# A change to a kernel

A Trainium2 kernel in Tile. Each change is traced through the code before it is run; then its result is given, and at the end why.

## The inputs

From the reference program:

~~~python
D_MODEL = 1024
BATCH = 1
SEQ = 2048
DEPTH = 1
HEAD_DIM = 64
D_MIX = D_MODEL
D_SB = D_MIX // 2
SB_HEADS = D_SB // HEAD_DIM
D_CONV = D_MIX // 4
CONV_GROUPS = D_CONV // HEAD_DIM
CONV_WIDTH = 3
D_POOL = D_MIX - D_SB - D_CONV
POOL_WINDOWS = (2, 4, 8, 16)
POOL_GROUPS = len(POOL_WINDOWS)
POOL_GROUP_DIM = D_POOL // POOL_GROUPS
D_IN = 3 * D_SB + 3 * D_CONV + D_POOL
SPLITS = (D_SB, 2 * D_SB, 3 * D_SB, 3 * D_SB + D_CONV, 3 * D_SB + 2 * D_CONV, 3 * D_SB + 3 * D_CONV)
D_FF = 4 * D_MODEL
Q_BLOCK = 128
DEEPNORM_ALPHA = (2 * DEPTH) ** 0.25
DEEPNORM_BETA = (8 * DEPTH) ** -0.25
LN_EPS = 1e-5
RMS_EPS = 1e-6
kernel_name = "hybrid_sb_attn_shortconv_pool_deepnorm"
_drawn_inputs = setup_inputs
def setup_inputs(seed: int = 0) -> dict:
    key = jax.random.key(seed)
    ks = jax.random.split(key, 16)
    f32 = jnp.float32
    x = jax.random.normal(ks[0], (BATCH, SEQ, D_MODEL), f32)
    w_in = jax.random.normal(ks[1], (DEPTH, D_MODEL, D_IN), f32) * D_MODEL ** -0.5
    conv_w = jax.random.normal(ks[2], (DEPTH, CONV_WIDTH, D_CONV), f32) * CONV_WIDTH ** -0.5
    pool_w = jax.random.normal(ks[3], (DEPTH, POOL_GROUPS, POOL_GROUP_DIM, POOL_GROUP_DIM), f32) * POOL_GROUP_DIM ** -0.5
    pool_scale = 1.0 + 0.1 * jax.random.normal(ks[4], (DEPTH, D_POOL), f32)
    mix_norm_g = 1.0 + 0.02 * jax.random.normal(ks[5], (DEPTH, D_MIX), f32)
    w_o = jax.random.normal(ks[6], (DEPTH, D_MIX, D_MODEL), f32) * (D_MIX ** -0.5) * DEEPNORM_BETA
    ln1_g = 1.0 + 0.02 * jax.random.normal(ks[7], (DEPTH, D_MODEL), f32)
    ln1_b = 0.02 * jax.random.normal(ks[8], (DEPTH, D_MODEL), f32)
    w_up = jax.random.normal(ks[9], (DEPTH, D_MODEL, D_FF), f32) * D_MODEL ** -0.5
    w_down = jax.random.normal(ks[10], (DEPTH, D_FF, D_MODEL), f32) * (D_FF ** -0.5) * DEEPNORM_BETA
    ln2_g = 1.0 + 0.02 * jax.random.normal(ks[11], (DEPTH, D_MODEL), f32)
    ln2_b = 0.02 * jax.random.normal(ks[12], (DEPTH, D_MODEL), f32)
    return {"x": x, "w_in": w_in, "conv_w": conv_w, "pool_w": pool_w,
            "pool_scale": pool_scale, "mix_norm_g": mix_norm_g, "w_o": w_o,
            "ln1_g": ln1_g, "ln1_b": ln1_b, "w_up": w_up, "w_down": w_down,
            "ln2_g": ln2_g, "ln2_b": ln2_b}
def setup_inputs(seed=0):
    import zlib
    import numpy as np
    out = dict(_drawn_inputs(seed))
    spreads = {}
    factors = {'mix_norm_g': 5.837, 'ln1_g': 2.741, 'ln1_b': 2.841, 'ln2_g': 2.829, 'ln2_b': 2.887}
    for name, (base, spread) in spreads.items():
        noise = np.random.default_rng([zlib.crc32(name.encode()), seed]).standard_normal(out[name].shape)
        drawn = base * np.exp(spread * noise) if base else spread * noise
        out[name] = __import__('jax').numpy.asarray(drawn.astype(out[name].dtype))
    for name, factor in factors.items():
        out[name] = (out[name] * factor).astype(out[name].dtype)
    return out
~~~

## The kernel

This version passes the check below.

~~~python
from contextlib import ExitStack
import heapq
import numpy as np
import concourse.bass as bass
import concourse.tile as tile
from concourse import mybir
from concourse.masks import make_identity
F = mybir.dt.float32
R = mybir.dt.float32r
AF = mybir.ActivationFunctionType
ALU = mybir.AluOpType
ENG = mybir.EngineType
PSUM = bass.MemoryType.PSUM
DRAM = bass.MemoryType.DRAM
P = 128
S = 2048
D = 1024
DFF = 4096
CH = 512
NC = S // CH
HEADS = 8
HD = 64
ND = D // P
HALF = 1024
NT = HALF // P
ALPHA = 2.0 ** 0.25
LN_EPS = 1e-5
RMS_EPS = 1e-6
WINDOWS = (2, 4, 8, 16)
MM = 0.22
FILL = (8, 8, 7, 7)
class Pace:
    def __init__(self):
        self.now, self.seq, self.heap = 0.0, 0, []
    def after(self, delay, fn):
        heapq.heappush(self.heap, (self.now + delay, self.seq, fn))
        self.seq += 1
    def step(self, dt):
        self.now += dt
        while self.heap and self.heap[0][0] <= self.now:
            heapq.heappop(self.heap)[2]()
    def flush(self):
        while self.heap:
            self.step(0.2)
class Kernel:
    def __init__(self, nc, tc, A, out):
        self.nc, self.tc, self.A, self.out = nc, tc, A, out
        self.pace = Pace()
        self.done = set()
        self.extra_busy = False
    def build(self):
        nc, tc = self.nc, self.tc
        with ExitStack() as ctx:
            const = ctx.enter_context(tc.tile_pool(name="const", bufs=1))
            dram = ctx.enter_context(tc.tile_pool(name="dram", bufs=1, space=DRAM))
            nc.scalar.preload_act_table_set("natural_log_exp_and_others")
            self.ident = const.tile([P, P], F, name="ident")
            make_identity(nc, self.ident)
            self.eps_ln = const.tile([P, 1], F, name="eps_ln")
            nc.vector.memset(self.eps_ln, LN_EPS)
            self.eps_rms = const.tile([P, 1], F, name="eps_rms")
            nc.vector.memset(self.eps_rms, RMS_EPS)
            def scratch(shape, name, n):
                return [[dram.tile(shape, F, name=f"{name}{c}_{i}") for i in range(n)] for c in range(NC)]
            self.qscr = scratch([2, HD, CH], "qscr", HEADS)
            self.kscr = scratch([2, HD, CH], "kscr", HEADS)
            self.vscr = scratch([4, P, 4, P], "vscr", 2)
            self.mscr = scratch([P, CH], "mscr", ND)
            self.x1scr = scratch([P, D], "x1scr", 4)
            self.tscr = scratch([P, 4, ND, P], "tscr", 2)
            with ExitStack() as c1:
                self.mixers(c1)
            with ExitStack() as c2:
                self.feed_forward(c2)
    def hi(self, dst, src, scale=None):
        if scale is None:
            self.nc.scalar.copy(dst, src)
        else:
            self.nc.scalar.activation(dst, src, AF.Identity, scale=scale)
    def lo(self, dst, src, hi, scale=None, eng=None):
        eng = eng or self.nc.vector
        if scale is None:
            eng.tensor_tensor(dst, src, hi.bitcast(F), ALU.subtract)
        else:
            eng.scalar_tensor_tensor(dst, src, scale, hi.bitcast(F), ALU.mult, ALU.subtract)
    def rsqrt(self, pool, var, eps, eps_t, shape, tag):
        nc = self.nc
        y = pool.tile(shape, F, name=f"{tag}y", tag=f"{tag}y", bufs=1)
        t = pool.tile(shape, F, name=f"{tag}t", tag=f"{tag}t", bufs=1)
        def first():
            nc.scalar.activation(y, var, AF.Ln, bias=eps_t)
            nc.scalar.activation(y, y, AF.Exp, scale=-0.5)
            nc.scalar.activation(t, y, AF.Square)
        def second():
            nc.vector.scalar_tensor_tensor(t, var, eps, t, ALU.add, ALU.mult)
            nc.vector.tensor_scalar(t, t, -0.5, 1.5, ALU.mult, ALU.add)
        return y, t, first, second
    def bcast(self, pool, name):
        t = pool.tile([P, D], F, name=name)
        self.nc.sync.dma_start(t, self.A[name].partition_broadcast(P))
        return t
    def layer_norm(self, pool, t, g, b, eng, then=None):
        nc = self.nc
        st = pool.tile([P, 2, 6], F, name="st", tag="st", bufs=2)
        mv = pool.tile([P, 2], F, name="mv", tag="mv", bufs=2)
        y, n, first, second = self.rsqrt(pool, mv[:, 1:2], LN_EPS, self.eps_ln, [P, 1], "ln")
        def stats():
            for i in range(2):
                nc.vector.bn_stats(st[:, i, :], t[:, i * 512:(i + 1) * 512])
            nc.vector.bn_aggr(mv, st)
        def apply():
            second()
            nc.vector.tensor_tensor(y, y, n, ALU.mult)
            nc.vector.tensor_scalar(t, t, mv[:, 0:1], y, ALU.subtract, ALU.mult)
            eng.tensor_tensor(t, t, g, ALU.mult)
            eng.tensor_tensor(t, t, b, ALU.add)
            if then:
                then()
        if then is None:
            stats()
            first()
            apply()
        else:
            stats()
            self.pace.after(1.5, first)
            self.pace.after(3.0, apply)
    def extra(self, fn):
        if self.extra_busy:
            self.pace.after(0.4, lambda: self.extra(fn))
            return
        self.extra_busy = True
        def free():
            self.extra_busy = False
        fn(self.ppd.tile([P, CH], F, name="dn", tag="dn", bufs=2), free)
    def mm(self, out, lhsT, rhs, start, stop):
        self.nc.tensor.matmul(out, lhsT, rhs, start=start, stop=stop)
    def mixers(self, ctx):
        nc, tc, A = self.nc, self.tc, self.A
        self.pa = p = ctx.enter_context(tc.tile_pool(name="att", bufs=1, reuse_waits="tile"))
        self.ppa = ctx.enter_context(tc.tile_pool(name="attps", bufs=1, space=PSUM, reuse_waits="tile"))
        self.ppd = ctx.enter_context(tc.tile_pool(name="denseps", bufs=1, space=PSUM, reuse_waits="tile"))
        self.blk = p.tile([P, P], F, name="blk")
        nc.vector.memset(self.blk, 0.0)
        nc.vector.memset(self.blk[0:HD, 0:HD], 1.0 / HD)
        nc.vector.memset(self.blk[HD:P, HD:P], 1.0 / HD)
        self.gain = p.tile([P, ND], F, name="gain")
        nc.sync.dma_start(self.gain, A["mix_g"])
        with tc.manual_schedule(engines={ENG.PE, ENG.Activation, ENG.DVE, ENG.Pool}):
            fill = self.dense()
            def pull(n):
                for _ in range(n):
                    if next(fill, None) is None:
                        self.pace.step(MM)
            def need(keys):
                tries = 0
                while not all(k in self.done for k in keys):
                    pull(1)
                    tries += 1
                    assert tries < 100000
            for n in self.attention(need):
                pull(n)
            for worked in fill:
                if not worked:
                    self.pace.step(MM)
            self.pace.flush()
    def rms(self, m, j, c, pool, who):
        nc, pace = self.nc, self.pace
        sq = pool.tile([P, CH], F, name=f"sq{who}")
        def square():
            nc.gpsimd.tensor_tensor(sq, m, m, ALU.mult)
            pace.after(2.5, lambda: self.extra(product))
        def product(ps, free):
            self.mm(ps, self.blk, sq, True, True)
            y, t, first, second = self.rsqrt(pool, ps, RMS_EPS, self.eps_rms, [P, CH], f"rms{who[0]}")
            def rest():
                second()
                free()
                nc.vector.scalar_tensor_tensor(y, m, self.gain[:, j:j + 1], y, ALU.mult, ALU.mult)
                nc.vector.tensor_tensor(y, y, t, ALU.mult)
                nc.sync.dma_start(self.mscr[c][j], y)
                self.done.add(("mix", c, j))
            pace.after(0.9, first)
            pace.after(2.7, rest)
        square()
    def dense(self):
        nc, tc, A, pace = self.nc, self.tc, self.A, self.pace
        with ExitStack() as ctx:
            pd = ctx.enter_context(tc.tile_pool(name="dense", bufs=1, reuse_waits="tile"))
            cw = pd.tile([P, 2, 3], F, name="cw")
            nc.sync.dma_start(cw, A["conv_w"])
            psc = pd.tile([P, 2], F, name="psc")
            nc.sync.dma_start(psc, A["pool_scale"])
            rcount = pd.tile([P, 2, 16], F, name="rcount")
            nc.sync.dma_start(rcount, A["rcount"])
            pw = []
            for i in range(2):
                w = pd.tile([P, P], F, name=f"pw{i}")
                nc.vector.memset(w, 0.0)
                nc.sync.dma_start(w[0:HD, 0:HD], A["pool_w"][2 * i])
                nc.sync.dma_start(w[HD:P, HD:P], A["pool_w"][2 * i + 1])
                pw.append(w)
            ucar = pd.tile([P, 2, 2], F, name="ucar")
            nc.vector.memset(ucar, 0.0)
            pcar = pd.tile([P, 2, 15], F, name="pcar")
            nc.vector.memset(pcar, 0.0)
            self.d = dict(pd=pd, cw=cw, psc=psc, rcount=rcount, pw=pw, ucar=ucar, pcar=pcar)
            groups = []
            for cs in ((0, 1), (2, 3)):
                for g in range(2):
                    groups += [("k", 2 + g, cs), ("q", g, cs), ("v", 4 + g, cs)]
            for c in range(NC):
                groups += [("c", 7, (c,)), ("h", 8, (c,)), ("b", 6, (c,)), ("p", 9, (c,))]
            loads = [0, 1, 2, 3, 0, 1, 2, 3]
            last = {}
            seq = []
            for gi, (kind, _, cs) in enumerate(groups):
                for c in cs:
                    lx = c if kind in "kqv" else 4 + c
                    last[lx] = (gi, c)
                    seq.append(lx)
            weights, xs = {}, {}
            def load_w(gi, urgent=False):
                src = A["w_in"][groups[gi][1]]
                hi, lo = [], []
                for half in range(2):
                    raw = pd.tile([P, 4, 256], F, name="wraw", tag="wraw", bufs=2)
                    nc.sync.dma_start(raw, src[half])
                    h = pd.tile([P, 4, 256], R, name="wh", tag="wh", bufs=4)
                    l = pd.tile([P, 4, 256], R, name="wl", tag="wl", bufs=4)
                    def split_hi(h=h, raw=raw):
                        self.hi(h, raw)
                    def split_lo(h=h, l=l, raw=raw, half2=0):
                        s = slice(2 * half2, 2 * half2 + 2)
                        self.lo(l[:, s], raw[:, s], h[:, s], eng=nc.gpsimd)
                    if urgent:
                        split_hi()
                        split_lo()
                        split_lo(half2=1)
                    else:
                        t0 = 3.5 + 4.0 * half
                        pace.after(t0, split_hi)
                        pace.after(t0 + 0.8, split_lo)
                        pace.after(t0 + 2.0, lambda f=split_lo: f(half2=1))
                    hi.append(h)
                    lo.append(l)
                weights[gi] = (hi, lo)
            def load_x(lx, urgent=False):
                c = loads[lx]
                xh, xl = [], []
                for d in range(ND):
                    raw = pd.tile([P, CH], F, name="xraw", tag="xraw", bufs=2)
                    nc.sync.dma_start(raw, A["xt"][c, d])
                    h = pd.tile([P, CH], R, name="xh", tag="xh", bufs=2 * ND)
                    l = pd.tile([P, CH], R, name="xl", tag="xl", bufs=2 * ND)
                    if urgent:
                        self.hi(h, raw)
                        self.lo(l, raw, h)
                    else:
                        t0 = 2.5 + 1.3 * d
                        pace.after(t0, lambda h=h, raw=raw: self.hi(h, raw))
                        pace.after(t0 + 0.7, lambda h=h, l=l, raw=raw: self.lo(l, raw, h, eng=nc.gpsimd))
                    xh.append(h)
                    xl.append(l)
                xs[lx] = (xh, xl)
            load_w(0, True)
            load_x(0, True)
            load_w(1)
            load_x(1)
            for gi, (kind, g, cs) in enumerate(groups):
                if gi not in weights:
                    load_w(gi)
                hi, lo = weights.pop(gi)
                for ci, c in enumerate(cs):
                    if ci == len(cs) - 1 and gi + 1 < len(groups) and gi + 1 not in weights:
                        load_w(gi + 1)
                    lx = c if kind in "kqv" else 4 + c
                    xh, xl = xs[lx]
                    for e in range(2):
                        ps = self.ppd.tile([P, CH], F, name="dn", tag="dn", bufs=2)
                        if kind == "v":
                            pv = ps.rearrange("p (j e) -> p j e", j=2)
                            for j in range(2):
                                ts = slice((2 * e + j) * P, (2 * e + j + 1) * P)
                                for d in range(ND):
                                    wh, wl = hi[d // 4][:, d % 4, :], lo[d // 4][:, d % 4, :]
                                    yield self.tick(pv[:, j, :], xh[d][:, ts], wh, d == 0, False, 0.5)
                                    yield self.tick(pv[:, j, :], xh[d][:, ts], wl, False, False, 0.5)
                                    yield self.tick(pv[:, j, :], xl[d][:, ts], wh, False, d == ND - 1, 0.5)
                        else:
                            es = slice(e * P, (e + 1) * P)
                            for d in range(ND):
                                wh, wl = hi[d // 4][:, d % 4, es], lo[d // 4][:, d % 4, es]
                                yield self.tick(ps, wh, xh[d], d == 0, False)
                                yield self.tick(ps, wh, xl[d], False, False)
                                yield self.tick(ps, wl, xh[d], False, d == ND - 1)
                        self.evacuate(kind, g, c, e, ps)
                    if last[lx] == (gi, c) and lx + 2 < len(loads):
                        load_x(lx + 2)
            while len([k for k in self.done if k[0] == "mix" and k[2] >= 4]) < 16:
                yield None
        with ExitStack() as ctx:
            pe = ctx.enter_context(tc.tile_pool(name="oproj", bufs=1, reuse_waits="tile"))
            yield from self.project_out(pe)
            while pace.heap:
                yield None
    def tick(self, out, lhsT, rhs, start, stop, cost=1.0):
        self.mm(out, lhsT, rhs, start, stop)
        self.pace.step(MM * cost)
        return True
    def evacuate(self, kind, g, c, e, ps):
        nc, pace, d = self.nc, self.pace, self.d
        pd = d["pd"]
        if kind == "v":
            vst = pd.tile([P, 2, 4, P], R, name="vst", tag="vst", bufs=1)
            pv = ps.rearrange("p (j h x) -> p j h x", j=2, h=4)
            vh, vl = vst[:, :, :, 0:HD], vst[:, :, :, HD:P]
            def low():
                self.lo(vl, pv, vh)
                for j in range(2):
                    nc.sync.dma_start(self.vscr[c][g - 4][:, :, 2 * e + j, :].rearrange("h p x -> p h x"),
                                      vst.bitcast(F)[:, j])
                if e == 1:
                    self.done.add(("v", c, g - 4))
            pace.after(0.3, lambda: self.hi(vh, pv))
            pace.after(1.1, low)
        elif kind in "qk":
            scr, scale = (self.qscr, -0.125) if kind == "q" else (self.kscr, None)
            h = pd.tile([P, CH], R, name="qh", tag="qh", bufs=1)
            l = pd.tile([P, CH], R, name="ql", tag="ql", bufs=1)
            pair = 2 * (g % 2) + e
            def low():
                self.lo(l, ps, h, scale)
                for hh in range(2):
                    t = scr[c][2 * pair + hh]
                    rows = slice(hh * HD, (hh + 1) * HD)
                    nc.sync.dma_start(t[0], h.bitcast(F)[rows])
                    nc.sync.dma_start(t[1], l.bitcast(F)[rows])
                self.done.add((kind, c, pair))
            pace.after(0.3, lambda: self.hi(h, ps, scale))
            pace.after(1.1, low)
        elif kind == "c":
            t = pd.tile([P, CH], F, name=f"cs{e}")
            d[f"cs{e}"] = t
            pace.after(0.3, lambda: nc.scalar.copy(t, ps))
        elif kind == "h":
            u = pd.tile([P, CH + 15], F, name="u", tag="pa", bufs=1)
            y, cw, ucar = d[f"cs{e}"], d["cw"], d["ucar"]
            def conv():
                nc.vector.tensor_copy(u[:, 0:2], ucar[:, e, :])
                nc.vector.tensor_tensor(u[:, 2:CH + 2], ps, y, ALU.mult)
                nc.vector.tensor_copy(ucar[:, e, :], u[:, CH:CH + 2])
                nc.vector.tensor_scalar(y, u[:, 0:CH], cw[:, e, 0:1], None, ALU.mult)
                nc.vector.scalar_tensor_tensor(y, u[:, 1:CH + 1], cw[:, e, 1:2], y, ALU.mult, ALU.add)
                nc.vector.scalar_tensor_tensor(y, u[:, 2:CH + 2], cw[:, e, 2:3], y, ALU.mult, ALU.add)
            pace.after(0.3, conv)
        elif kind == "b":
            y = d[f"cs{e}"]
            def gate():
                nc.vector.tensor_tensor(y, ps, y, ALU.mult)
                pace.after(1.2, lambda: self.rms(y, 4 + e, c, pd, f"b{e}"))
            pace.after(0.3, gate)
        else:
            self.pool_mixer(c, e, ps)
    def pool_mixer(self, c, i, ps):
        nc, pace, d = self.nc, self.pace, self.d
        pd, pcar, rcount = d["pd"], d["pcar"], d["rcount"]
        W = CH + 15
        a = pd.tile([P, W], F, name="pa", tag="pa", bufs=1)
        s1 = pd.tile([P, W], F, name="pb", tag="pb", bufs=1)
        s2 = pd.tile([P, W], F, name="pc", tag="pc", bufs=1)
        pl = pd.tile([P, CH], F, name=f"pl{i}")
        def evac():
            nc.vector.tensor_copy(a[:, 0:15], pcar[:, i, :])
            nc.scalar.copy(a[:, 15:W], ps)
        def sums():
            nc.vector.tensor_copy(pcar[:, i, :], a[:, CH:W])
            nc.gpsimd.tensor_tensor(s1[:, 1:W], a[:, 1:W], a[:, 0:W - 1], ALU.add)
            if i == 0:
                nc.gpsimd.tensor_tensor(s2[HD:P, 3:W], s1[HD:P, 3:W], s1[HD:P, 1:W - 2], ALU.add)
            else:
                nc.gpsimd.tensor_tensor(s2[:, 3:W], s1[:, 3:W], s1[:, 1:W - 2], ALU.add)
                nc.gpsimd.tensor_tensor(s1[:, 7:W], s2[:, 7:W], s2[:, 3:W - 4], ALU.add)
                nc.gpsimd.tensor_tensor(s2[HD:P, 15:W], s1[HD:P, 15:W], s1[HD:P, 7:W - 8], ALU.add)
        def pooled():
            k = 16 if c == 0 else 0
            for half, (s, w) in enumerate(((s1, WINDOWS[2 * i]), (s2, WINDOWS[2 * i + 1]))):
                r = slice(half * HD, (half + 1) * HD)
                if k:
                    nc.vector.tensor_tensor(pl[r, 0:k], s[r, 15:15 + k], rcount[r, i, :], ALU.mult)
                    nc.vector.tensor_tensor(pl[r, 0:k], pl[r, 0:k], a[r, 15:15 + k], ALU.subtract)
                nc.vector.scalar_tensor_tensor(pl[r, k:], s[r, 15 + k:W], 1.0 / w, a[r, 15 + k:W],
                                               ALU.mult, ALU.subtract)
        def product(po, free):
            self.mm(po, d["pw"][i], pl, True, True)
            def scaled():
                nc.scalar.activation(pl, po, AF.Identity, scale=d["psc"][:, i:i + 1])
                free()
            pace.after(0.9, scaled)
            pace.after(2.0, lambda: self.rms(pl, 6 + i, c, pd, f"b{i}"))
        wait = 5.5 if i else 3.0
        pace.after(0.3, evac)
        pace.after(1.0, sums)
        pace.after(1.0 + wait, pooled)
        pace.after(3.0 + wait, lambda: self.extra(product))
    def project_out(self, pe):
        nc, A, pace = self.nc, self.A, self.pace
        g1, b1 = self.bcast(pe, "ln1_g"), self.bcast(pe, "ln1_b")
        wo = ([], [])
        def load_mix(c):
            mh, ml = [], []
            for e in range(ND):
                raw = pe.tile([P, CH], F, name="mraw", tag="mraw", bufs=2)
                nc.sync.dma_start(raw, self.mscr[c][e])
                h = pe.tile([P, CH], R, name="mh", tag="mh", bufs=ND)
                l = pe.tile([P, CH], R, name="ml", tag="ml", bufs=ND)
                t0 = 3.0 + 1.3 * e
                pace.after(t0, lambda h=h, raw=raw: self.hi(h, raw))
                pace.after(t0 + 0.7, lambda h=h, l=l, raw=raw: self.lo(l, raw, h, eng=nc.gpsimd))
                mh.append(h)
                ml.append(l)
            return mh, ml
        for e in range(ND):
            raw = pe.tile([P, D], F, name="woraw", tag="woraw", bufs=2)
            nc.sync.dma_start(raw, A["w_o"][e])
            h = pe.tile([P, D], R, name=f"woh{e}")
            l = pe.tile([P, D], R, name=f"wol{e}")
            t0 = 6.0 + 3.0 * e
            pace.after(t0, lambda h=h, raw=raw: self.hi(h, raw))
            for i in range(2):
                s = slice(512 * i, 512 * (i + 1))
                pace.after(t0 + 1.0 + 1.3 * i,
                           lambda h=h, l=l, raw=raw, s=s: self.lo(l[:, s], raw[:, s], h[:, s], eng=nc.gpsimd))
            wo[0].append(h)
            wo[1].append(l)
        hold = 31.0
        for c in range(NC):
            while not all(("mix", c, j) in self.done for j in range(ND)):
                yield None
            mh, ml = load_mix(c)
            wait = pace.now + max(hold, 15.0)
            hold = 0.0
            while pace.now < wait:
                yield None
            for t in range(4):
                r = pe.tile([P, D], F, name="r", tag="r", bufs=3)
                row = c * CH + t * P
                nc.sync.dma_start(r, A["x"][row:row + P, :])
                ts = slice(t * P, (t + 1) * P)
                for dd in range(2):
                    gs = slice(dd * 512, (dd + 1) * 512)
                    ps = self.ppd.tile([P, CH], F, name="dn", tag="dn", bufs=2)
                    for e in range(ND):
                        wh, wl = wo[0][e][:, gs], wo[1][e][:, gs]
                        yield self.tick(ps, mh[e][:, ts], wh, e == 0, False)
                        yield self.tick(ps, mh[e][:, ts], wl, False, False)
                        yield self.tick(ps, ml[e][:, ts], wh, False, e == ND - 1)
                    pace.after(0.3, lambda r=r, gs=gs, ps=ps: nc.vector.scalar_tensor_tensor(
                        r[:, gs], r[:, gs], ALPHA, ps, ALU.mult, ALU.add))
                def finish(c=c, t=t, r=r):
                    nc.sync.dma_start(self.x1scr[c][t], r)
                    for dd in range(2):
                        pace.after(3.0, lambda dd=dd: self.transposed(c, t, r, pe, dd))
                pace.after(1.2, lambda r=r, finish=finish: self.layer_norm(pe, r, g1, b1, nc.vector, finish))
    def transposed(self, c, t, r, pe, dd):
        nc, pace = self.nc, self.pace
        th = pe.tile([P, 4, P], R, name="x1h", tag="x1h", bufs=2)
        tl = pe.tile([P, 4, P], R, name="x1l", tag="x1l", bufs=2)
        ds = slice(4 * dd, 4 * dd + 4)
        def turn(ps, free):
            tp = ps.rearrange("p (i t) -> p i t", i=4)
            for i in range(4):
                d = 4 * dd + i
                nc.tensor.transpose(out=tp[:, i, :], in_=r[:, d * P:(d + 1) * P], identity=self.ident)
            def low():
                self.lo(tl, tp, th)
                nc.sync.dma_start(self.tscr[c][0][:, t, ds, :], th.bitcast(F))
                nc.sync.dma_start(self.tscr[c][1][:, t, ds, :], tl.bitcast(F))
                free()
            pace.after(0.3, lambda: self.hi(th, tp))
            pace.after(1.0, low)
        self.extra(turn)
    def attention(self, need):
        nc, pace, p, pp = self.nc, self.pace, self.pa, self.ppa
        macros = [(c, h, sg) for c in range(NC) for h in range(HEADS) for sg in range(c, -1, -1)]
        units = [(m, j) for m in range(len(macros)) for j in range(4)]
        M = {}
        heads = {}
        def prep(m):
            if m >= len(macros):
                return
            c, h, sg = macros[m]
            need([("q", c, h // 2), ("k", sg, h // 2), ("v", sg, h // 4)])
            if (c, h) not in heads:
                q = p.tile([P, 2, CH], F, name="q", tag="q", bufs=2)
                src = self.qscr[c][h].rearrange("a r t -> r a t")
                nc.sync.dma_start(q[0:HD], src)
                nc.sync.dma_start(q[HD:P], src)
                heads[c, h] = dict(q=q.bitcast(R), carry=[None] * 4)
            k = p.tile([P, CH], F, name="k", tag="k", bufs=2)
            nc.sync.dma_start(k, self.kscr[sg][h].rearrange("a r t -> (a r) t"))
            v = p.tile([P, 4, P], F, name="v", tag="v", bufs=2)
            nc.sync.dma_start(v, self.vscr[sg][h // 4][h % 4])
            M[m] = dict(k=k.bitcast(R), v=v.bitcast(R), head=heads[c, h], diag=sg == c, sg=sg, c=c, h=h, g=[])
        def scores(u):
            if u >= len(units):
                return
            m, j = units[u]
            mm = M[m]
            w = (j + 1) * P if mm["diag"] else CH
            z = pp.tile([P, CH], F, name="z", tag="z", bufs=4)
            q = mm["head"]["q"]
            for b in range(2):
                self.mm(z[:, 0:w], q[:, b, j * P:(j + 1) * P], mm["k"][:, 0:w], b == 0, b == 1)
            mm[j] = dict(z=z, w=w)
        def select(t, cols, sign):
            nc.gpsimd.affine_select(t[:, cols], t[:, cols], pattern=[[-sign, P]], compare_op=ALU.is_gt,
                                    fill=0.0, base=0, channel_multiplier=sign)
        def unit(u):
            m, j = units[u]
            return M[m], M[m][j], j
        def soft_abs(u):
            if u >= len(units):
                return
            mm, x, j = unit(u)
            z, w = x["z"], x["w"]
            e = x["e"] = p.tile([P, CH], F, name="e", tag="e", bufs=3)
            nc.scalar.activation(e[:, 0:w], z[:, 0:w], AF.Abs)
            if mm["diag"]:
                x["z"] = p.tile([P, CH], F, name="zc", tag="zc", bufs=3)
                nc.scalar.copy(x["z"][:, 0:w], z[:, 0:w])
                select(x["z"], slice(j * P, (j + 1) * P), 1)
        def soft_exp(u):
            if u >= len(units):
                return
            mm, x, j = unit(u)
            e, w = x["e"], x["w"]
            nc.scalar.activation(e[:, 0:w], e[:, 0:w], AF.Exp, scale=-1.0)
        def soft_ln(u):
            if u >= len(units):
                return
            mm, x, j = unit(u)
            e, w = x["e"], x["w"]
            nc.scalar.activation(e[:, 0:w], e[:, 0:w], AF.Ln, bias=1.0)
            if mm["diag"]:
                select(e, slice(j * P, (j + 1) * P), 1)
        def add_max(u):
            if u < 0 or u >= len(units):
                return
            mm, x, j = unit(u)
            z, w, e = x["z"], x["w"], x["e"]
            nc.vector.scalar_tensor_tensor(e[:, 0:w], z[:, 0:w], 0.0, e[:, 0:w], ALU.max, ALU.add)
        def scan_head(u):
            if u < 0 or u >= len(units):
                return
            mm, x, j = unit(u)
            w, e = x["w"], x["e"]
            g = x["g"] = p.tile([P, CH], F, name="g", tag="g", bufs=8)
            if mm["diag"]:
                nc.vector.tensor_copy(g[:, w - 1:w], e[:, w - 1:w])
            else:
                nc.vector.tensor_tensor(g[:, w - 1:w], e[:, w - 1:w], mm["head"]["carry"][j], ALU.add)
            mm["g"].append(g)
        def scan(u):
            if u < 0 or u >= len(units):
                return
            mm, x, j = unit(u)
            z, w, e, g = x["z"], x["w"], x["e"], x["g"]
            nc.vector.tensor_tensor_scan(g[:, w - 2::-1], e[:, w - 2::-1], z[:, w - 1:0:-1], g[:, w - 1:w],
                                         ALU.add, ALU.subtract)
        def carry(u):
            if u < 0 or u >= len(units):
                return
            mm, x, j = unit(u)
            if mm["sg"]:
                cr = mm["head"]["carry"][j] = p.tile([P, 1], F, name=f"carry{j}", bufs=2)
                nc.vector.tensor_tensor(cr, x["g"][:, 0:1], x["z"][:, 0:1], ALU.subtract)
        def block_of(s):
            m, b = divmod(s - 5, 4)
            return (m, b) if s >= 5 and m < len(macros) else None
        def turn(s):
            at = block_of(s)
            if at is None:
                return
            m, b = at
            mm = M[m]
            tp = pp.tile([P, CH], F, name="tp", tag="tp", bufs=1)
            for j in range(b if mm["diag"] else 0, 4):
                nc.tensor.transpose(out=tp[:, j * P:(j + 1) * P], in_=mm["g"][j][:, b * P:(b + 1) * P],
                                    identity=self.ident)
            mm["tp", b] = tp
        def weights(s):
            at = block_of(s)
            if at is None:
                return
            m, b = at
            mm = M[m]
            t0 = b * P if mm["diag"] else 0
            a = p.tile([P, CH], F, name="at", tag="at", bufs=2)
            nc.scalar.activation(a[:, t0:], mm["tp", b][:, t0:], AF.Exp, scale=-1.0)
            if mm["diag"]:
                select(a, slice(t0, t0 + P), -1)
            mm["at", b] = a
        def halves_hi(s):
            at = block_of(s)
            if at is None:
                return
            m, b = at
            mm = M[m]
            t0 = b * P if mm["diag"] else 0
            th = p.tile([P, CH], R, name="th", tag="th", bufs=2)
            tl = p.tile([P, CH], R, name="tl", tag="tl", bufs=2)
            a = mm["at", b]
            nc.vector.tensor_copy(th[:, t0:], a[:, t0:])
            mm["t", b] = (th, tl)
        def halves_lo(s):
            at = block_of(s)
            if at is None:
                return
            m, b = at
            mm = M[m]
            t0 = b * P if mm["diag"] else 0
            th, tl = mm["t", b]
            eng = nc.vector if mm["diag"] else nc.gpsimd
            self.lo(tl[:, t0:], mm["at", b][:, t0:], th[:, t0:], eng=eng)
        def values(s):
            at = block_of(s)
            if at is None:
                return
            m, b = at
            mm = M[m]
            hd = mm["head"]
            t0 = b * P if mm["diag"] else 0
            if mm["diag"] and b == 0:
                hd["o"] = pp.tile([P, CH], F, name="o", tag="o", bufs=1)
            th, tl = mm["t", b]
            end = mm["sg"] == 0 and b == 3
            self.mm(hd["o"][:, t0:], mm["v"][:, b, :], th[:, t0:], mm["diag"] and b == 0, False)
            self.mm(hd["o"][:, t0:], mm["v"][:, b, :], tl[:, t0:], False, end)
            if end:
                finish(mm)
        def finish(mm):
            c, h, o = mm["c"], mm["h"], mm["head"]["o"]
            if h % 2 == 0:
                M["mix"] = p.tile([P, CH], F, name="mixr", tag="mixr", bufs=2)
            mix = M["mix"]
            own = slice((h % 2) * HD, (h % 2) * HD + HD)
            other = slice(HD - own.start, P - own.start)
            nc.scalar.copy(mix[own], o[other])
            pace.after(0.3, lambda: nc.vector.tensor_tensor(mix[own], o[own], mix[own], ALU.add))
            if h % 2:
                pace.after(3.5, lambda: self.rms(mix, h // 2, c, p, "a"))
        prep(0)
        scores(0)
        scores(1)
        soft_abs(0)
        for s in range(len(units) + 9):
            if s % 4 == 0:
                prep(s // 4 + 1)
            n = FILL[macros[min(s // 4, len(macros) - 1)][0]]
            weights(s - 1)
            soft_exp(s)
            add_max(s - 1)
            halves_hi(s - 2)
            yield n // 2
            scores(s + 2)
            soft_abs(s + 1)
            scan_head(s - 1)
            yield n // 4
            soft_ln(s)
            scan(s - 1)
            halves_lo(s - 2)
            carry(s - 1)
            turn(s)
            values(s - 3)
            yield n - n // 2 - n // 4
            pace.step(0.8)
    def feed_forward(self, ctx):
        nc, tc, A = self.nc, self.tc, self.A
        p = ctx.enter_context(tc.tile_pool(name="ff", bufs=1, reuse_waits="tile"))
        pp = ctx.enter_context(tc.tile_pool(name="ffps", bufs=1, space=PSUM, reuse_waits="tile"))
        FG = 2
        g2, b2 = self.bcast(p, "ln2_g"), self.bcast(p, "ln2_b")
        for half in range(2):
            xh, xl = [], []
            for th in range(2):
                c = 2 * half + th
                for i, dst in enumerate((xh, xl)):
                    t = p.tile([P, 4, ND, P], F, name=f"x1{i}{th}")
                    nc.sync.dma_start(t, self.tscr[c][i])
                    dst.append(t.bitcast(R))
            y = [p.tile([P, D], F, name=f"y{t}") for t in range(NT)]
            for g in range(DFF // (P * FG)):
                hid = []
                for fi in range(FG):
                    f = g * FG + fi
                    raw = p.tile([P, ND, P], F, name="uraw", tag="wraw", bufs=2)
                    nc.sync.dma_start(raw, A["w_up"][f])
                    wh = p.tile([P, ND, P], R, name="uh", tag="uh", bufs=2)
                    wl = p.tile([P, ND, P], R, name="ul", tag="ul", bufs=2)
                    self.hi(wh, raw)
                    self.lo(wl, raw, wh, eng=nc.gpsimd)
                    hh = p.tile([P, HALF], R, name="hh", tag="hh", bufs=3)
                    hl = p.tile([P, HALF], R, name="hl", tag="hl", bufs=3)
                    for th in range(2):
                        ts = slice(th * 512, (th + 1) * 512)
                        ps = pp.tile([P, 512], F, name="up", tag="up", bufs=3)
                        for d in range(ND):
                            self.mm(ps, wh[:, d, :], xh[th][:, :, d, :], d == 0, False)
                            self.mm(ps, wh[:, d, :], xl[th][:, :, d, :], False, False)
                            self.mm(ps, wl[:, d, :], xh[th][:, :, d, :], False, d == ND - 1)
                        rl = p.tile([P, 512], F, name="rl", tag="rl", bufs=2)
                        nc.scalar.activation(rl, ps, AF.Relu)
                        nc.scalar.activation(hh[:, ts], rl, AF.Square)
                        nc.vector.scalar_tensor_tensor(rl, ps, 0.0, rl, ALU.max, ALU.mult)
                        self.lo(hl[:, ts], rl, hh[:, ts])
                    draw = p.tile([P, D], F, name="draw", tag="wraw", bufs=2)
                    nc.sync.dma_start(draw, A["w_down"][f * P:(f + 1) * P, :])
                    dh = p.tile([P, D], R, name="dh", tag="dh", bufs=3)
                    dl = p.tile([P, D], R, name="dl", tag="dl", bufs=3)
                    self.hi(dh, draw)
                    self.lo(dl, draw, dh, eng=nc.gpsimd)
                    hid.append((hh, hl, dh, dl))
                for t in range(NT):
                    ts = slice(t * P, (t + 1) * P)
                    for dd in range(2):
                        ds = slice(dd * 512, (dd + 1) * 512)
                        ps = pp.tile([P, 512], F, name="dn", tag="dn", bufs=3)
                        for fi, (hh, hl, dh, dl) in enumerate(hid):
                            self.mm(ps, hh[:, ts], dh[:, ds], fi == 0, False)
                            self.mm(ps, hh[:, ts], dl[:, ds], False, False)
                            self.mm(ps, hl[:, ts], dh[:, ds], False, fi == FG - 1)
                        if g == 0:
                            nc.vector.tensor_copy(y[t][:, ds], ps)
                        else:
                            nc.vector.tensor_tensor(y[t][:, ds], ps, y[t][:, ds], ALU.add)
            for t in range(NT):
                o = p.tile([P, D], F, name="o", tag="o", bufs=1)
                nc.sync.dma_start(o, self.x1scr[2 * half + t // 4][t % 4])
                nc.vector.scalar_tensor_tensor(o, o, ALPHA, y[t], ALU.mult, ALU.add)
                self.layer_norm(p, o, g2, b2, nc.gpsimd)
                row = half * HALF + t * P
                nc.sync.dma_start(self.out[row:row + P, :], o)
def kernel(**inputs):
    import concourse.bacc as bacc
    from concourse.bass_utils import run_bass_kernel_spmd
    a = {k: np.asarray(v) for k, v in inputs.items()}
    x = a["x"][0]
    con = np.ascontiguousarray
    pos = np.arange(16)
    rc = np.zeros((P, 2, 16), np.float32)
    for g, w in enumerate(WINDOWS):
        rc[(g % 2) * HD:(g % 2 + 1) * HD, g // 2, :] = 1.0 / np.minimum(pos + 1, w)
    arrays = {
        "x": con(x),
        "xt": con(x.reshape(NC, CH, ND, P).transpose(0, 2, 3, 1)),
        "w_in": con(a["w_in"][0].reshape(2, 4, P, 10, 256).transpose(3, 0, 2, 1, 4)),
        "w_o": con(a["w_o"][0].reshape(ND, P, D)),
        "w_up": con(a["w_up"][0].reshape(ND, P, DFF // P, P).transpose(2, 1, 0, 3)),
        "w_down": con(a["w_down"][0]),
        "conv_w": con(a["conv_w"][0].reshape(3, 2, P).transpose(2, 1, 0)),
        "pool_w": con(a["pool_w"][0]),
        "pool_scale": con(a["pool_scale"][0].reshape(2, P).T),
        "mix_g": con(a["mix_norm_g"][0].reshape(ND, P).T),
        "rcount": rc,
        "ln1_g": con(a["ln1_g"][0]),
        "ln1_b": con(a["ln1_b"][0]),
        "ln2_g": con(a["ln2_g"][0]),
        "ln2_b": con(a["ln2_b"][0]),
    }
    nc = bacc.Bacc("TRN2", target_bir_lowering=False, num_devices=1)
    aps = {k: nc.dram_tensor(f"in_{k}", v.shape, F, kind="ExternalInput").ap() for k, v in arrays.items()}
    out = nc.dram_tensor("out", (S, D), F, kind="ExternalOutput").ap()
    with tile.TileContext(nc) as tc:
        Kernel(nc, tc, aps, out).build()
    r = run_bass_kernel_spmd(nc, [{f"in_{k}": v for k, v in arrays.items()}], core_ids=[0])
    return r.results[0]["out"].reshape(1, S, D)
~~~

## The check

Each version is built for the chip and then run in the instruction-level simulator with its race detector on. The run must end, and the outputs must be finite and agree with the reference within bounds. A version can fail by a data race, a semaphore race, a deadlock, NaN or inf, wrong values, a read of memory that it has not written, or a refusal by the build. The simulator fills memory that was never written with NaN and refuses most reads of bytes that still belong to an earlier tile. Tile gives a tile its slot at its first write; tiles of one tag take their slots in the order in which the code first writes them, while other ready work may be reordered; a deadlock over slots is found when the kernel is built.

## Change 1, to the kernel above

~~~diff
--- before.py
+++ after.py
@@ -165,13 +165,13 @@
             self.pace.flush()
     def rms(self, m, j, c, pool, who):
         nc, pace = self.nc, self.pace
-        sq = pool.tile([P, CH], F, name=f"sq{who}")
+        sq = self.pa.tile([P, CH], F, name="sq", tag=f"sq{who[0]}")
         def square():
             nc.gpsimd.tensor_tensor(sq, m, m, ALU.mult)
             pace.after(2.5, lambda: self.extra(product))
         def product(ps, free):
             self.mm(ps, self.blk, sq, True, True)
-            y, t, first, second = self.rsqrt(pool, ps, RMS_EPS, self.eps_rms, [P, CH], f"rms{who[0]}")
+            y, t, first, second = self.rsqrt(self.pa, ps, RMS_EPS, self.eps_rms, [P, CH], "rms")
             def rest():
                 second()
                 free()
@@ -311,7 +311,7 @@
         nc, pace, d = self.nc, self.pace, self.d
         pd = d["pd"]
         if kind == "v":
-            vst = pd.tile([P, 2, 4, P], R, name="vst", tag="vst", bufs=1)
+            vst = pd.tile([P, 2, 4, P], R, name="vst", tag="stage", bufs=1)
             pv = ps.rearrange("p (j h x) -> p j h x", j=2, h=4)
             vh, vl = vst[:, :, :, 0:HD], vst[:, :, :, HD:P]
             def low():
@@ -325,8 +325,8 @@
             pace.after(1.1, low)
         elif kind in "qk":
             scr, scale = (self.qscr, -0.125) if kind == "q" else (self.kscr, None)
-            h = pd.tile([P, CH], R, name="qh", tag="qh", bufs=1)
-            l = pd.tile([P, CH], R, name="ql", tag="ql", bufs=1)
+            hl = pd.tile([P, 2, CH], R, name="qhl", tag="stage", bufs=1)
+            h, l = hl[:, 0], hl[:, 1]
             pair = 2 * (g % 2) + e
             def low():
                 self.lo(l, ps, h, scale)
@@ -409,7 +409,7 @@
         def load_mix(c):
             mh, ml = [], []
             for e in range(ND):
-                raw = pe.tile([P, CH], F, name="mraw", tag="mraw", bufs=2)
+                raw = pe.tile([P, CH], F, name="mraw", tag="woraw", bufs=2)
                 nc.sync.dma_start(raw, self.mscr[c][e])
                 h = pe.tile([P, CH], R, name="mh", tag="mh", bufs=ND)
                 l = pe.tile([P, CH], R, name="ml", tag="ml", bufs=ND)
@@ -463,8 +463,8 @@
                 pace.after(1.2, lambda r=r, finish=finish: self.layer_norm(pe, r, g1, b1, nc.vector, finish))
     def transposed(self, c, t, r, pe, dd):
         nc, pace = self.nc, self.pace
-        th = pe.tile([P, 4, P], R, name="x1h", tag="x1h", bufs=2)
-        tl = pe.tile([P, 4, P], R, name="x1l", tag="x1l", bufs=2)
+        th = pe.tile([P, 4, P], R, name="x1h", tag="x1h", bufs=1)
+        tl = pe.tile([P, 4, P], R, name="x1l", tag="x1l", bufs=1)
         ds = slice(4 * dd, 4 * dd + 4)
         def turn(ps, free):
             tp = ps.rearrange("p (i t) -> p i t", i=4)
@@ -595,7 +595,7 @@
             m, b = at
             mm = M[m]
             t0 = b * P if mm["diag"] else 0
-            a = p.tile([P, CH], F, name="at", tag="at", bufs=2)
+            a = p.tile([P, CH], F, name="at", tag="at", bufs=4)
             nc.scalar.activation(a[:, t0:], mm["tp", b][:, t0:], AF.Exp, scale=-1.0)
             if mm["diag"]:
                 select(a, slice(t0, t0 + P), -1)
@@ -607,8 +607,8 @@
             m, b = at
             mm = M[m]
             t0 = b * P if mm["diag"] else 0
-            th = p.tile([P, CH], R, name="th", tag="th", bufs=2)
-            tl = p.tile([P, CH], R, name="tl", tag="tl", bufs=2)
+            th = p.tile([P, CH], R, name="th", tag="th", bufs=3)
+            tl = p.tile([P, CH], R, name="tl", tag="tl", bufs=3)
             a = mm["at", b]
             nc.vector.tensor_copy(th[:, t0:], a[:, t0:])
             mm["t", b] = (th, tl)
@@ -653,7 +653,7 @@
         scores(0)
         scores(1)
         soft_abs(0)
-        for s in range(len(units) + 9):
+        for s in range(len(units) + 10):
             if s % 4 == 0:
                 prep(s // 4 + 1)
             n = FILL[macros[min(s // 4, len(macros) - 1)][0]]
@@ -671,7 +671,7 @@
             halves_lo(s - 2)
             carry(s - 1)
             turn(s)
-            values(s - 3)
+            values(s - 4)
             yield n - n // 2 - n // 4
             pace.step(0.8)
     def feed_forward(self, ctx):
~~~

### Trace

1. Hunks in the diff's order.
 - `rms`: `sq` moves to pool `att` under tags `sqa` and `sqb`, one slot each. `y`/`t` move to `att` under shared tags `rmsy`/`rmst`, one slot each.
 - `evacuate`, "v": `vst` takes tag `stage`, bufs=1.
 - `evacuate`, "qk": `qh`/`ql` become halves of one `[P, 2, CH]` tile, tag `stage`.
 - `load_mix`: `mraw` takes tag `woraw`, bufs=2, shared with the w_o raw tiles.
 - `transposed`: `x1h`/`x1l` go from 2 slots to 1.
 - `at` goes to 4 slots, `th`/`tl` to 3.
 - The attention loop grows to `len(units) + 10`, and `values` moves to `s - 4`.

2. Space, in bytes per partition.
 - `att` now holds blk 512, gain 32, q 8192, k 4096, v 4096, e 6144, zc 6144, g 16384, at 8192, th+tl 12288, mixr 4096, sq 4096 and rms 4096. With carries at about 256, this comes to about 78624. The earlier figure was 68384.
 - `dense` now holds small tiles 1320, wraw 8192, wh+wl 32768, xraw 4096, xh+xl 65536, stage 4096, cs 4096, pa/pb/pc 6324 and pl 4096, which is 130524. The earlier figure was 142812.
 - The dense phase with about 520 for `const` is 209668, down from 211716.
 - `oproj` holds g1/b1 8192, woraw 8192, mh+ml 32768, woh+wol 65536, r 12288 and x1 4096, which is 131072 plus about 256 of small tiles. With `att` and `const` this is about 210472.
 - The Trainium skill's SBUF page gives about 208 KiB usable. Both phases fit, with about 2,300 bytes left in the tighter one.

3. Does one `sqb` slot for both halves block Pool?
 - The `b` group evacuates e=0 at t. The square comes at t+1.5 and its product at t+4.0, if `extra` is free.
 - The second half needs 24 ticks of 0.22, which is 5.28, plus about three `pace.step(0.8)`. Its square is therefore near t+9.2.
 - An attention `rms` can hold `extra_busy` for 2.7, and the retry adds 0.4, putting the product near t+7.1. Rounding to 0.8 steps adds some more.
 - The pool mixer's two squares lie about 10 apart.
 - The margin is thin, but the usual order is product first, then the next square.

4. Can the shared `rmsy`/`rmst` be overwritten while live? `rest` runs `second()`, `free()`, the two gain operations and `dma_start` in one call. Another product can start only after `free()`, and its `first` is 0.9 later still. All readers of the old tile are therefore emitted earlier, and the slot wait orders the DMA read.

5. The `stage` tile.
 - `h, l = hl[:, 0], hl[:, 1]` are each `[P, 512]`, and `h.bitcast(F)[rows]` gives `[64, 512]`, as the scratch tile expects.
 - `hi` comes at +0.3, and `lo` with the DMAs at +1.1. The next evacuation is at least 5.28 later, for "v" too (48 ticks at half cost).
 - Both tile shapes take 4096 bytes. The single slot turns over with its readers already emitted.

6. `mraw` in tag `woraw`: which tiles are first written in which order?
 - `project_out` first runs `for e in range(ND)` with `nc.sync.dma_start(raw, A["w_o"][e])`. That writes woraw 0..7.
 - It then calls `load_mix(0)`, which writes mraw 0..7 by `nc.sync.dma_start(raw, self.mscr[c][e])`.
 - The tag has two slots and mraw0 is the ninth tile, so seven of the eight w_o tiles must be released before it is written. Their splits are emitted in order here, so it needs the slot of woraw6.

7. When are the releasing instructions emitted? Let N be `pace.now` at entry.
 - w_o splits: `t0 = 6.0 + 3.0 * e`. The Activation copy of woraw0 is at N+6, that of woraw6 at N+24. Its Pool halves are at N+25 and N+26.3.
 - mix splits: `t0 = 3.0 + 1.3 * e`. The Activation copy of mraw0 is at N' + 3.0, where N' is the time `load_mix(0)` is called.

8. Is N' late enough?
 - `hold = 31.0` looks like the guard, but it is read in `wait = pace.now + max(hold, 15.0)`, after `mh, ml = load_mix(c)`.
 - The gate before it is `while not all(("mix", c, j) in self.done ...)`.
 - For c=0, the entries j=4..7 are done, because `dense` leaves only once all 16 such entries exist.
 - The entries j=0..3 come from attention chunk 0, which is only 8 macros or 32 steps. `dense` needs 1536 k/q/v ticks and then 768 more at 7 or 8 per step, so it ends well into chunk 2 or 3.
 - The gate is open at once, no yield occurs, and N' = N.

9. The engine orders that result.
 - Inside `manual_schedule`, Activation, Pool, DVE and PE keep the code's order.
 - Activation meets `hi(mh0, mraw0)` at N+3.0, ahead of `hi(woh0, woraw0)` at N+6 and `hi(woh6, woraw6)` at N+24.
 - `hi(mh0, mraw0)` needs mraw0's DMA.
 - That DMA needs woraw6's slot, and woraw6 itself must first be loaded after woraw4 is released.
 - Each release needs an Activation copy queued behind `hi(mh0, mraw0)`.
 - The cycle is closed: Activation copy, mraw0 DMA, slot of woraw6, later Activation copy.

10. Could reordering on the sync queue break it? SP is not in the manual set, but tiles of one tag are first written in code order, so mraw0 cannot go before woraw2. Even woraw2 waits for woraw0's copy at N+6, which is already behind the stuck instruction. No schedule escapes.

11. `x1h`/`x1l` with one slot: `turn` emits `hi` at +0.3, then `lo`, both DMAs and `free()` at +1.0. The next `turn` needs `extra`, so its first write follows those reads in the code.

12. `values(s - 4)`.
 - At step 20, `halves_hi(18)` writes `th`, while blocks 17 and 16 are live. Block 15 was read at step 19. Three slots suffice.
 - `at` has two live tiles.
 - The last block is 4·79+8 = 324, whose values run at s=328, inside `range(330)`.
 - For `o`, macro m ends at step 4m+12 and the next head's first write is at 4m+13. `finish` emits its copy at once and its add at +0.3, inside the closing 0.8 step.
 - `v` of macro m+2 is first used at step 4m+17, after macro m's last read at 4m+12.

13. Weighing: the shared `woraw` tag makes a circular wait on every schedule, one that the build's slot allocation should report before any value is computed. The thin `sqb` margin ranks second and is only possible. The forecast is a deadlock over slots at the start of the output projection.

Verdict before the run: it deadlocks (chance of passing: 3 in 100).

### Result

The version deadlocked.

~~~text
DeadlockException: Deadlock detected!
Tile q_12131 (needed by I-12132, InstDMACopy from kernel.py::496) is waiting for a slot of tag 'q' (without tag= or offset=, a tile's tag is its name) of pool 'att' (bufs=2); all of that tag's slots are held by q_10930, q_11508.
Tile tp_11189 (needed by I-11190, InstMatmult from kernel.py::588) is waiting for a slot of tag 'tp' (without tag= or offset=, a tile's tag is its name) of pool 'attps' (bufs=1); all of that tag's slots are held by tp_11157.
Tile v_10935 (needed by I-10936, InstDMACopy from kernel.py::502) is waiting for a slot of tag 'v' (without tag= or offset=, a tile's tag is its name) of pool 'att' (bufs=2); all of that tag's slots are held by v_10638, v_10799.
Tile woraw_11076 (needed by I-11077, InstDMACopy from kernel.py::424) is waiting for a slot of tag 'woraw' (without tag= or offset=, a tile's tag is its name) of pool 'oproj' (bufs=2); all of that tag's slots are held by woraw_11068, woraw_11072.
Tile k_11388 (needed by I-11389, InstDMACopy from kernel.py::500) is waiting for a slot of tag 'k' (without tag= or offset=, a tile's tag is its name) of pool 'att' (bufs=2); all of that tag's slots are held by k_11132, k_11268.
Tile r_12376 (needed by I-12377, InstDMACopy from kernel.py::447) is waiting for a slot of tag 'r' (without tag= or offset=, a tile's tag is its name) of pool 'oproj' (bufs=3); all of that tag's slots are held by r_11549, r_11789, r_12075.
If the tiles on a line above must be live at the same time, raise bufs= for their tag or give some of them another tag.
  line 773, in kernel: with tile.TileContext(nc) as tc:
~~~

## Trying a fix

Steps 6 to 10 found this fault: woraw_11076 is the third w_o tile, and woraw_11068 and woraw_11072 hold both slots because their copies stand behind `hi(mh0, mraw0)`. A repair must call `load_mix(0)` after the last w_o split, at N+29.3; a separate two-slot tag would overrun space.

~~~diff
--- before.py
+++ after.py
@@ -433,11 +433,10 @@
             wo[0].append(h)
             wo[1].append(l)
-        hold = 31.0
+        ready = pace.now + 31.0
         for c in range(NC):
-            while not all(("mix", c, j) in self.done for j in range(ND)):
+            while pace.now < ready or not all(("mix", c, j) in self.done for j in range(ND)):
                 yield None
             mh, ml = load_mix(c)
-            wait = pace.now + max(hold, 15.0)
-            hold = 0.0
+            wait = pace.now + 15.0
             while pace.now < wait:
                 yield None
~~~

Now `load_mix(0)` runs at N+31 or later, after every w_o copy and split is emitted, so mraw0 waits only on earlier instructions. Its own splits end at 12.8, inside the wait of 15.0. Space is unchanged. The message lists no `sqb` tile although it stalls after the dense groups, which eases step 3's worry. The later start of the projection shifts the interleaving with attention; that is the remaining risk, and a small one. Chance of passing: 88 in 100.

The patched version passed the check.

The pass confirms that calling `load_mix(0)` at N+31 or later ends the circular wait; the patched version was not run on a chip. The patch cures the fault for the check and keeps the shared tag. It gives up the overlap of chunk 0's mix loads with the w_o splits. "A repair must call `load_mix(0)`" is false: a one-slot `mraw` tag, at 212520 of about 212,800, or later mix splits could also serve. No other hunk was tested alone.

## Why change 1 failed

The rule that decides the case is that tiles of one tag are first written in code order, which the check states. The Activation order is read from `manual_schedule` in the code. The original kernel had the same `load_mix` timing and was protected by the separate tag `mraw`, bufs=2. The q, k, v, tp and r lines of the message are likely consequences.

On a chip. The build stops while the instructions are being ordered, so no program exists and nothing reaches a chip.

The trace in hindsight. The forecast was right, and steps 6 to 10 decided it. Step 10 also foresaw that woraw2 would already be stuck.

One detail of step 12 needs care: the add of `finish` at +0.3 mostly comes in the fill pulled right after `values(s - 4)`, where two ticks of 0.22 already make 0.44. It reaches the closing 0.8 step where half-cost ticks sum to less than 0.3. Both places precede step 4m+13, so the conclusion on `o` stands. The tick counts 1536 and 768 and the last block 324 with values at 328 recount. The byte totals 209668 and 210472 add up from step 2's own terms, but its 1320, 6324 and 520 leave out the padding of each tile to 32 bytes per partition. With it the totals are 209792 and 210528, and a one-slot `mraw` tag would make 212576. All three still fit in about 212,800.

Step 9 rests on reading `manual_schedule` as keeping code order, which the printed code names but does not define. The single `sqb` slot that step 3 doubts stays in the patched version, as do the tight space, the `stage` tile and `values(s - 4)`. That version passed, so none of them fails this check.

To carry over. When a delayed-emission kernel merges two tile groups into one slot tag, compare the tiles' first-write order with the order in which their releasing reads reach an in-order engine. Also check whether a hold meant to separate them stands before or after the second group's reads are scheduled.
